# A change to a kernel

A Trainium2 kernel in raw Bass. Each change is traced through the code before it is run; then its result is given, and at the end why.

## The inputs

From the reference program:

~~~python
D_MODEL = 1024
BATCH = 1
SEQ = 512
DEPTH = 1
MEM_LEN = 256
RET_HEADS = 4
RET_HEAD_DIM = 128
RET_WIDTH = RET_HEADS * RET_HEAD_DIM
DIFF_HEADS = 4
DIFF_HALF_DIM = 64
DIFF_V_DIM = 2 * DIFF_HALF_DIM
DIFF_WIDTH = DIFF_HEADS * DIFF_V_DIM
MIX_WIDTH = RET_WIDTH + DIFF_WIDTH
IN_COLS = 4 * RET_WIDTH + 3 * DIFF_WIDTH
MEM_HEADS = 4
MEM_HEAD_DIM = D_MODEL // MEM_HEADS
D_FF = 2816
CHUNK = 128
Q_BLOCK = 128
EPS = 1e-6
NEG_BIG = -1e30
NEG_INF = -1e30
BIG = 1e30
NSA_HEADS = 16
NSA_GROUPS = 4
NSA_HPG = NSA_HEADS // NSA_GROUPS
NSA_DH = 64
NSA_SCALE = NSA_DH ** -0.5
CMP_BLOCK = 32
CMP_STRIDE = 16
CMP_HIDDEN = 128
SEL_BLOCK = 64
SEL_TOPK = 16
N_LOCAL_FORCED = 2
WINDOW = 512
SEL_QBLOCK = 32
WIN_QBLOCK = 128
ML_HEADS = 4
ML_DH = 128
ML_CHUNK = 64
CONV_WIDTH = 4
MEM_DH = 128
MEM_SCALE = MEM_DH ** -0.5
D_FF_2 = -(-8 * D_MODEL // (3 * 256)) * 256
N_BRANCH = 3
NSA_Q = NSA_HEADS * NSA_DH
NSA_KV = NSA_GROUPS * NSA_DH
ML_W = ML_HEADS * ML_DH
def setup_inputs(seed=0):
    out = dict(first_inputs(seed))
    for name, value in second_inputs(seed + 1).items():
        if name != "x":
            out[name + "_2"] = value
    return out
def setup_inputs(seed=0):
    import zlib
    import numpy as np
    out = dict(_drawn_inputs(seed))
    spreads = {}
    factors = {'norm_ffn1': 3.304,
     'ret_norm': 5.545,
     'diff_q_norm': 4.184,
     'diff_k_norm': 4.155,
     'diff_norm': 3.497,
     'norm_mem_q': 8.0,
     'norm_mem_kv': 8.0,
     'mem_q_norm': 8.0,
     'mem_k_norm': 8.0,
     'norm_ffn2': 6.054,
     'cmp_pe_k_2': 64.0,
     'ml_conv_b_2': 28.545,
     'g_mem_2': 5.377,
     'cmp_w1_k_2': 5.018,
     'cmp_w2_k_2': 5.064,
     'cmp_pe_v_2': 8.0,
     'ml_head_g_2': 8.0}
    for name, (base, spread) in spreads.items():
        noise = np.random.default_rng([zlib.crc32(name.encode()), seed]).standard_normal(out[name].shape)
        drawn = base * np.exp(spread * noise) if base else spread * noise
        out[name] = __import__('jax').numpy.asarray(drawn.astype(out[name].dtype))
    for name, factor in factors.items():
        out[name] = (out[name] * factor).astype(out[name].dtype)
    return out
~~~

## The kernel

This version passes the check below. Parts that the changes do not touch are left out, as marked.

~~~python
from contextlib import ExitStack, contextmanager
import numpy as np
import concourse.bass as bass
from concourse import mybir
F32 = mybir.dt.float32
F32R = mybir.dt.float32r
ACT = mybir.ActivationFunctionType
ALU = mybir.AluOpType
AX = mybir.AxisListType
P = 128
D = 1024
T = 512
M = 256
KD = D // P
TT = T // P
MT = M // P
FF = 2816
KF = FF // P
EPS = 1e-6
NEG = -1e30
HEADS = 4
CMP_L, CMP_S, CMP_N = 32, 16, 31
# ... lines 23 to 25 left out
SLOTS = 6
RING = 4
CHUNKS = (4, 7, 4, 7)
EARLY = ((6, (0, 1)), (4, (2, 3)), (1, ()))
G_FFN1, G_MIX, G_MEMQ, G_MEMKV, G_FFN2, G_OUT, G_PRE2, G_MEM2, G_POST2, G_PREF2, G_POSTF2 = range(0, 88, 8)
C_RET, C_DQ, C_DK, C_DN = 88, 89, 90, 91
C_MQ, C_MK = 92, 94
# ... lines 33 to 37 left out
NPAR = C_PE + CMP_L
K_ID, K_ONE, K_BLK = 0, 128, 256
K_BASE = 384
K_CAUS = 0
K_CAUST = 512
K_CUM = 1024
K_CADD = 1536
# ... lines 45 to 48 left out
CLEAR = dict(cleared=1)
# ... lines 50 to 54 left out
OUT_X = dict(products=8, splits=8, highs=8, hhis=KD, hlos=KD, xs=8, squares=8, sums=8)
# ... lines 56 to 58 left out
MEM_NORM = dict(stats=1, free3=1, rcp=1, rinv=1, mems=1)
MIX = dict(products=36, splits=36, highs=36, free0=8, free1=8, free2=7, free3=2, free4=25, free5=25, free6=17, free7=9,
           strips=4, decays=4, scores=48, stats=17, spreads=16, sqs=16, rcp=16, rinv=16, normed=16, negmax=16, exps=32,
           dve=71, probs=16, turned=16, outs=8, gated=3, cats=4, hhis=KD, hlos=KD, plows=3, xs=8, squares=8, sums=8,
# ... lines 63 to 71 stand in the diff
NSA = dict(products=4, splits=4, highs=4, free0=1, free1=1, free2=1, free3=1 + NP, heads=1, twins=1,
           scores=8 + NJ, free4=4 + NP, free5=4 + NP, cmps=4, exps=4 + NJ,
           dve=20 + NJ, probs=4 + NJ, turned=4 + NJ, free6=4 + NP, outs=2, free7=2)
GATES = dict(outs=1, free7=1, gates=1, acts=5, free2=1, dve=4, stats=2, free3=2, turned=1, free6=1)
SPREAD = dict(scores=8, free4=4, free5=4)
ML = dict(products=4, splits=4, highs=4, free0=2, free1=1, free2=1, heads=1, dve=15, convs=2, exps=4, scores=4, free4=2,
          free5=2, outs=1, turned=1, free6=1, free7=1, sqs=1, stats=1, free3=1, rcp=1, rinv=1, cats=1)
MEM2 = dict(products=3, splits=1, highs=1, free0=1, free1=1, free2=1, scores=4, free4=2, free5=2, negmax=4, exps=4,
            dve=4, probs=4, turned=4, free6=4, outs=1, free7=1)
# ... lines 81 to 88 stand in the diff
    (KF // 2, FFN_UP, [8] * 4), (1, FFN_DOWN, [k for k in CHUNKS for _ in range(KD)]),
]
def slots_used(panels):
# ... lines 92 to 98 stand in the diff
        self.turn, self.events = None, {}
    def at(self, name, more=0):
        value = self.base.get(name, 0) + more
        if self.turn is not None and self.events.get(name, 0):
            value = self.turn * self.events[name] + value
        return value
    def past(self, events, turns=1):
        for name, k in events.items():
            self.base[name] = self.base.get(name, 0) + k * turns
        for slot, k in slot_loads(events):
            self.base[f"loads{slot}"] = self.base.get(f"loads{slot}", 0) + k * turns
    @contextmanager
    def turns(self, engine, turns, events):
        with engine.Fori(0, turns) as i:
            self.turn = i
            self.events = {**events, **{f"loads{s}": k for s, k in slot_loads(events)}}
            yield i
        self.turn, self.events = None, {}
        self.past(events, turns)
def build(nc, xT, memT, mem2T, par, con, tab, headtab, w8, w7, w4, gatew, cmpw1, cmpw2, outT):
    with ExitStack() as ctx:
# ... lines 120 to 125 left out
        bank = [ctx.enter_context(nc.psum_tensor(f"bank{b}", [P, 512], F32)) for b in range(8)]
        x = sb("x", KD, T)
        hhi, hlo = sbr("hhi", KD, T), sbr("hlo", KD, T)
        hid = sb("hid", KF, T)
# ... lines 130 to 132 left out
        memh = sb("memh", KD, M)
        slot = [sb(f"slot{s}", KD, P) for s in range(RING)]
        slot += [hid[:, t:t + 2, :].rearrange("p a (b c) -> p (a b) c", c=P) for t in (16, 20)]
        parts = [sbr(f"parts{s}", 2, KD, P) for s in range(2)]
        params = sb("params", NPAR)
# ... lines 138 to 143 left out
        rinv = sb("rinv", T)
        silu = sb("silu", 3, T)
        qs = sb("qs", 2, T)
        ks = sb("ks", 2, T)
        vs = sb("vs", T)
        PT = sb("PT", TT, T)
        sc = sb("sc", 2, T)
        ex = sb("ex", 3, T)
        lanes = sb("lanes", 64)
# ... lines 153 to 162 left out
        big8 = big[:, :].rearrange("p (k t) -> p k t", k=KD)
# ... lines 164 to 169 left out
        sqh = silu[:, 1:3, :]
# ... lines 171 to 178 left out
        gate_rows = hid[0:GATE_COLS, 17, :]
        vb_all = hid[:, 16:18, :].rearrange("p a (b c) -> p (a b) c", c=2 * P)
        rows = hid[:, 18:22, :]
# ... lines 182 to 187 stand in the diff
        negM, emb = big8[:, 0:HEADS, :], big8[:, HEADS:2 * HEADS, :]
        ident, ones, blocks64 = consts[:, K_ID:K_ID + P], consts[:, K_ONE:K_ONE + P], consts[:, K_BLK:K_BLK + P]
        negmax, esum = lanes[:, 0:2], lanes[:, 4:8]
        negmax4, maxs4, vsum = lanes[:, 0:4], lanes[:, 20:24], lanes[:, 24:40]
        ms, root_ms = hp[:, 0:8], hp[:, 8:16]
        nlam, dn_gain, rsm = lanes[:, 8:9], lanes[:, 9:10], lanes[:, 10:14]
# ... lines 194 to 206 left out
        loaded = [sem(f"slot{s}_loaded") for s in range(SLOTS)]
# ... lines 208 to 211 left out
        free = [sem(f"bank{b}_free") for b in range(8)]
        products = sem("panel_products")
        stats = sem("sums_over_partitions")
        scores = sem("scores_made")
        turned = sem("probs_turned")
        outs = sem("attention_out")
        gates_made = sem("gates_made")
        rcp = sem("reciprocal_mean_square")
        spreads = sem("inverse_rms_spread")
        normed = sem("head_normed")
        gated = sem("gate_silus")
        plows = sem("low_parts_by_pool")
        h32s = sem("h_tiles")
        hlos = sem("h_low_parts")
        xs = sem("x_tiles")
        negmaxs = sem("negated_maxima")
        probs = sem("probabilities")
        cmps = sem("shifted_compressed_scores")
        cats = sem("head_outputs")
        mems = sem("memory_normed")
        pads = sem("padding_zeroed")
        dves = sem("vector_steps")
        rinvs = sem("inverse_rms")
        squares = sem("squares")
        sqs = sem("head_squares")
        hhis = sem("h_high_parts")
        exps = sem("exponentials")
        convs = sem("conv_silus")
        acts = sem("scalar_steps")
        sums = sem("square_sums")
        cleared = sem("sum_cleared")
        highs = sem("panel_high_parts")
        splits = sem("panels_split")
# ... lines 245 to 248 left out
        def _(sp):
            n = Counts()
            panel = {8: 0, 7: 0, 4: 0}
            source = {8: w8, 7: w7, 4: w4}
            before = RING
            for phase, (turns, events, ktiles) in enumerate(STREAM):
# ... lines 255 to 260 stand in the diff
                        sp.wait_ge(products, n.at("products", p + 1 - RING))
                        dst, i, d = slot[p % RING][:, :, :], (p - 8) // 5, (p - 8) % 5
                        if p < 8:
                            step = 4 if p < 4 else 3
                            first_v = at + 2 + (0 if p < 4 else 16)
                            src = w8[first_v:first_v + 3 * step + 1:step, :, 2 * (p % 4):2 * (p % 4) + 2, :]
                            src = src.rearrange("h p k c -> p h (k c)")
                            dst = dst.rearrange("p (h k) c -> p h (k c)", h=HEADS)
                        elif p < 28:
                            src = w8[at + (16 + 3 * i + d if d < 2 else 4 * i + (0, 1, 3)[d - 2])]
                        else:
                            src = w8[at + p]
                        sp.dma_start(dst, src).then_inc(loaded[p % RING], 16)
                    panel[8] += 36
                    before = RING
# ... lines 276 to 300 left out
        def _(pool):
# ... lines 302 to 305 left out
            def clear_sum(stat):
                pool.wait_ge(stats, n.at("stats", stat))
                pool.memset(ssum[:, :], 0.0).then_inc(cleared, 1)
            def add_square(k, parity, width=T):
                pool.wait_ge(squares, n.at("squares", k + 1))
                pool.wait_ge(sums, n.at("sums", k))
                pool.tensor_tensor(ssum[:, 0:width], ssum[:, 0:width], sq[:, parity, 0:width],
                                   ALU.add).then_inc(sums, 1)
# ... lines 314 to 318 left out
            def split(nth, j, product=None, kt=KD, load=1):
                if product != "act":
                    pool.wait_ge(loaded[j], 16 * n.at(f"loads{j}", load))
                    pool.wait_ge(products, n.at("products", product))
                w, (high, low) = slot[j][:, 0:kt, :], (parts[nth % 2][:, c, 0:kt, :] for c in range(2))
                if product != "act":
                    pool.tensor_tensor(high, w, nought.unsqueeze(2).to_broadcast([P, KD, P]), ALU.add).then_inc(highs, 1)
                pool.wait_ge(highs, n.at("highs", nth + 1))
                pool.tensor_tensor(low, w, high.bitcast(F32), ALU.subtract).then_inc(splits, 1)
            def split_turns(turns, events, panels, last=None, between=None):
                with n.turns(pool, turns, events) as i:
                    for nth, j in enumerate(panels):
                        split(nth, j, "act" if last is None else last[nth] if nth < 2 else panels[nth - 2] + 1)
                        if nth == 1 and between is not None:
                            between(i)
# ... lines 334 to 357 left out
            def out_product(events):
                cleared_before_turns()
                for q in range(KD):
                    split(q, q % RING, "act")
                    if q >= 2:
                        add_square(q - 2, q % 2)
                for k in range(KD - 2, KD):
                    add_square(k, k % 2)
                n.past(events)
            sum_tiles(0)
            n.past(SQUARES)
# ... lines 369 to 376 stand in the diff
            clear_sum(0)
            pool.wait_ge(cleared, n.at("cleared", 1))
            for p in range(30, 36):
                split(p, p % RING, "act")
                add_square(p - 30, p % 2)
            for k in range(KD - 2, KD):
# ... lines 383 to 390 stand in the diff
            n.past(RESCALE)
            n.past(NORM)
            n.past(GATES)
# ... lines 394 to 396 left out
            pool.wait_ge(free[3], n.at("free3"))
            pool.wait_ge(free[6], n.at("free6"))
            def group_gates(i):
                pool.wait_ge(outs, n.at("outs"))
                pool.wait_ge(probs, n.at("probs"))
# ... lines 402 to 405 left out
                pool.tensor_copy(ggate[:, :, :], gates[:, :, bass.ds(i * 12, 12)]).then_inc(heads, 1)
# ... lines 407 to 418 left out
        def _(pe):
# ... lines 420 to 459 left out
            def emptied(b, more=0):
                pe.wait_ge(free[b], n.at(f"free{b}", more))
            def stat(k, matrix, *sources):
                emptied(3, k)
                width = sources[0].shape[1]
                for a, s in enumerate(sources):
                    mm = pe.matmul(bank[3][:, 0:width], matrix, s, start=(a == 0),
                                   stop=(a == len(sources) - 1))
                mm.then_inc(stats, 1)
# ... lines 469 to 501 left out
            def scores_of(k, lhs, rhs, width):
                b = 4 + k % 2
                emptied(b, k // 2)
                for a in range(len(lhs)):
                    mm = pe.matmul(bank[b][:, 0:width], lhs[a], rhs[a], start=(a == 0), stop=(a == len(lhs) - 1))
                mm.then_inc(scores, 1)
            def turn_probs(k, tile, source, p):
                pe.wait_ge(probs, n.at("probs", p))
                emptied(6, k)
                for b in range(tile):
                    mm = pe.transpose(bank[6][:, b * P:(b + 1) * P], source[:, b * P:(b + 1) * P], ident)
                mm.then_inc(turned, 1)
# ... lines 514 to 522 left out
                for tail in tails:
                    tail()
            pe.wait_ge(consts_loaded, 16)
            n.past(SQUARES)
# ... lines 527 to 534 stand in the diff
                pe.wait_ge(splits, n.at("splits", p + 1))
                for t in range(TT):
                    tokens = slice(t * P, (t + 1) * P)
# ... lines 538 to 540 left out
                    for j in range(2):
                        k = 2 * q + j
                        if ready is not None and t == 0:
                            pe.wait_ge(hhis, ready - KD + k + 1)
# ... lines 545 to 578 left out
            def spread(v, w=1):
                pe.wait_ge(rinvs, n.at("rinv", v + 1))
                for t in range(TT):
                    r = rinv[:, t * P:(t + 1) * P] if w == 2 else root_ms[:, t:t + 1].to_broadcast([P, P])
                    mm = pe.transpose(bank[3][:, t * P:(t + 1) * P], r, ident)
                mm.then_inc(spreads, 1)
# ... lines 585 to 741 left out
            for p in range(30, 36):
                dense(p, 0, 24)
            n.past(MIX)
# ... lines 745 to 783 stand in the diff
            norm()
            n.past(RESCALE)
            norm()
# ... lines 787 to 797 left out
            mm.then_inc(outs, 1)
# ... lines 799 to 994 left out
        def _(act):
# ... lines 996 to 1007 left out
            def root(k):
                act.wait_ge(rcp, n.at("rcp", k + 1))
                act.activation(rinv[:, :], var[:, :], ACT.Sqrt).then_inc(rinvs, 1)
# ... lines 1011 to 1013 left out
            def copy(out, source, b, scale=1.0):
                act.activation(out, source, ACT.Copy, scale=scale).then_inc(free[b], 1)
            def high_part(nth, j, product, load=1, kt=KD):
                act.wait_ge(loaded[j], 16 * n.at(f"loads{j}", load))
                if product is not None:
                    act.wait_ge(products, n.at("products", product))
                act.activation(parts[nth % 2][:, 0, 0:kt, :], slot[j][:, 0:kt, :], ACT.Copy).then_inc(highs, 1)
# ... lines 1021 to 1032 left out
            def x_square(k):
                act.wait_ge(xs, n.at("xs", k + 1))
                square(k, k % 2, x[:, k, :])
# ... lines 1036 to 1108 left out
            def exponential(k, width):
                act.wait_ge(negmaxs, n.at("negmax", k + 1))
                act.activation(ex[:, k % 3, 0:width], sc[:, k % 2, 0:width], ACT.Exp, bias=negmax[:, k % 2:k % 2 + 1],
                               accum_out=esum[:, k % 3:k % 3 + 1]).then_inc(exps, 1)
            def place_turned(k, i, blocks):
                act.wait_ge(turned, n.at("turned", k + 1))
                copy(PT[:, 0:blocks, i * P:(i + 1) * P],
                     bank[6][:, 0:blocks * P].rearrange("p (a b) -> p a b", a=blocks), 6)
            act.wait_ge(x_loaded, 16)
            for k in range(KD):
                square(k, k % 2, x[:, k, :], first=True)
            n.past(SQUARES)
# ... lines 1121 to 1126 stand in the diff
                act.activation(sqh[:, v % 2, :], bank[b][:, :], ACT.Square).then_inc(sqs, 1)
                copy(out, bank[b][:, :], b, gain)
            def head_root(v, w=1):
                act.wait_ge(rcp, n.at("rcp", v + 1))
                if w == 2:
                    act.activation(rinv[:, :].rearrange("p (a b) -> p a b", b=64),
                                   ms[:, 0:8].unsqueeze(2).to_broadcast([P, 8, 64]), ACT.Sqrt).then_inc(rinvs, 1)
                else:
                    act.activation(root_ms[:, 0:4], ms[:, 0:4], ACT.Sqrt).then_inc(rinvs, 1)
            def row_exponentials(i, row):
                act.wait_ge(negmaxs, n.at("negmax", 4 * i + row + 1))
                for m in range(2):
                    a, width = 2 * (row % 2) + m, (row + 1) * P
                    act.activation(exm[a][:, 0:width], scm[a][:, 0:width], ACT.Exp, bias=negmax4[:, a:a + 1],
                                   accum_out=esum[:, a:a + 1]).then_inc(exps, 1)
            def load_decay(i):
                act.dma_start(decay, headtab[i]).then_inc(decays, 16)
            def load_slope(i):
# ... lines 1145 to 1152 stand in the diff
            load_slope(0)
            load_decay(0)
            act.wait_ge(dves, n.at("dve", 2))
            act.wait_ge(stats, n.at("stats", 1))
            act.activation(le, bank[3][:, 0:2], ACT.Exp).then_inc(free[3], 1)
# ... lines 1158 to 1160 left out
            for i in range(HEADS):
                q, k, rq, rk, rg = range(8 + 5 * i, 13 + 5 * i)
                if i >= 1:
# ... lines 1164 to 1167 left out
                    act.wait_ge(outs, n.at("outs", 2 * (i - 1) + 1))
# ... lines 1169 to 1214 left out
            act.wait_ge(outs, n.at("outs", 2 * i + 2))
            head_squares(NORM_R[i], 7, hid[:, i, :], params[:, C_RET:C_RET + 1])
            head_root(NORM_R[i])
            act.wait_ge(normed, n.at("normed", NORM_D[i] + 1))
# ... lines 1219 to 1221 left out
            for p in range(30, 36):
                high_part(p, p % RING, p - 1, load=1 + p // RING)
                x_square(p - 30)
            for k in range(KD - 2, KD):
# ... lines 1226 to 1255 stand in the diff
            act.dma_start(w1c[:, :, :], cmpw1).then_inc(cmp_loaded, 16)
            root(0)
            for k in range(KD):
                act.wait_ge(xs, n.at("xs", k + 1))
# ... lines 1260 to 1262 left out
            act.wait_ge(outs, n.at("outs", 1))
# ... lines 1264 to 1267 left out
            act.wait_ge(free[2], n.at("free2", 1))
# ... lines 1269 to 1411 left out
        def _(dve):
            n = Counts()
            def reciprocal_mean(k, r, scale, eps, width=T):
                dve.wait_ge(stats, n.at("stats", k + 1))
                dve.tensor_scalar(var[:, 0:width], bank[3][:, 0:width], scale, eps, ALU.mult, ALU.add).then_inc(free[3], 1)
                dve.wait_ge(free[3], n.at("free3", k + 1))
                dve.reciprocal(var[:, 0:width], var[:, 0:width]).then_inc(rcp, 1)
                dve.wait_ge(rinvs, n.at("rinv", r + 1))
            def scaled(out, source, gain, width=T):
                return dve.scalar_tensor_tensor(out, source, gain, rinv[:, 0:width], ALU.mult, ALU.mult)
# ... lines 1422 to 1477 left out
            def out_x():
                n.past(CLEAR)
                low_parts(hid)
                for k in range(KD):
                    dve.wait_ge(products, n.at("products", k + 1))
                    dve.tensor_tensor(x[:, k, :], bank[k % 2][:, :], x[:, k, :], ALU.add).then_inc(xs, 1)
                n.past(OUT_X)
# ... lines 1485 to 1493 left out
            def normalise(k, width, gate=None, d_more=0, e_more=0, buffers=(ex[:, 0, :], ex[:, 1, :], ex[:, 2, :])):
# ... lines 1495 to 1500 left out
                if gate is None:
                    dve.tensor_scalar(e, e, r, None, ALU.mult).then_inc(probs, 1)
                else:
                    dve.tensor_scalar(e, e, r, gate, ALU.mult, ALU.mult).then_inc(probs, 1)
            no_mask = tables[:, K_CAUS:K_CAUS + M]
# ... lines 1506 to 1509 left out
            dve.tensor_scalar(tables[:, K_CAUS:K_CAUS + T], tables[:, K_CAUS:K_CAUS + T], -1.0, None, ALU.mult)
            n.past(SQUARES)
            norm(G_FFN1)
            n.past(SQUARES)
# ... lines 1514 to 1519 stand in the diff
                done[0] += 1
                return done[0]
            def inverse_mean(v, scale, eps, w=1):
                dve.wait_ge(stats, n.at("stats", 1 + v + 1))
                s = step(dve.tensor_scalar(ms[:, 0:4 * w], bank[3][:, 0:4 * w], scale, eps, ALU.mult, ALU.add))
                dve.wait_ge(dves, n.at("dve", s))
                dve.reciprocal(ms[:, 0:4 * w], ms[:, 0:4 * w]).then_inc(rcp, 1)
            def spread_scaled(v, tile, copied, count):
                dve.wait_ge(copied, count)
                dve.wait_ge(spreads, n.at("spreads", v + 1))
                dve.tensor_tensor(tile, tile, bank[3][:, :], ALU.mult).then_inc(normed, 1)
            def decayed(i, j):
                dve.wait_ge(scores, n.at("scores", 12 * i + 8 + j + 1))
                dve.tensor_tensor(PTr[:, j, j * P:T], bank[4 + j % 2][:, 0:T - j * P], decay[:, 0:T - j * P],
                                  ALU.mult).then_inc(free[4 + j % 2], 1)
# ... lines 1535 to 1558 left out
            def low_tile(k, nth, count=1):
                dve.wait_ge(hhis, n.at("hhis", nth))
                dve.tensor_tensor(hlo[:, k, :], hid[:, k, :], hhi[:, k, :].bitcast(F32), ALU.subtract).then_inc(hlos, count)
# ... lines 1562 to 1630 left out
            low_tile(3, 8, KD - 4)
            for m in range(KD):
                dve.wait_ge(products, n.at("products", 28 + m + 1))
                dve.tensor_tensor(x[:, m, :], bank[(20 + m) % 3][:, :], x[:, m, :], ALU.add).then_inc(xs, 1)
# ... lines 1635 to 1654 stand in the diff
            ffn_down(G_MEM2)
            reciprocal_mean(0, 0, 1.0 / D, EPS)
            for k in range(KD):
                scaled(x[:, k, :], x[:, k, :], params[:, G_OUT + k:G_OUT + k + 1]).then_inc(xs, 1)
# ... lines 1659 to 1662 left out
            dve.tensor_tensor(ifp[:, :, :], g4[:, :, 48:56],
                              params[:, C_GATEB:C_GATEB + 8].unsqueeze(1).to_broadcast([P, TT, 8]),
                              ALU.add).then_inc(free[2], 1)
            dve.wait_ge(free[2], n.at("free2", 1))
# ... lines 1667 to 1697 left out
                def step(instruction):
                    instruction.then_inc(dves, 1)
                    done[0] += 1
# ... lines 1701 to 1826 left out
TOTAL = {"xs": 1 + 2 * KD + 3 * KD}
# ... lines 1828 to 1860 left out
    I = {k: _np.asarray(v) for k, v in inputs.items()}
# ... lines 1862 to 1867 left out
    w8, w7, w4 = [], [], []
# ... lines 1869 to 1894 left out
    w8.extend(_panels(_np, win, [two(kv(0, g), kv(1, g)) for g in range(GROUPS)]))
# ... lines 1896 to 1951 left out
~~~

## The check

Each version is built for the chip and then run in the instruction-level simulator with its race detector on. The run must end, and the outputs must be finite and agree with the reference within bounds. A version can fail by a data race, a semaphore race, a deadlock, NaN or inf, wrong values, a read of memory that it has not written, or a refusal by the build. The simulator fills memory that was never written with NaN and refuses most reads of bytes that still belong to an earlier tile.

## Change 1, to the kernel above

~~~diff
--- before.py
+++ after.py
@@ -63,9 +63,11 @@
            cleared=1)
 NORM_Q, NORM_K, NORM_D, NORM_R = (0, 3, 7, 11), (1, 5, 9, 13), (2, 6, 10, 14), (4, 8, 12, 15)
 LATE = (0, 1, 2, 4, 5, 6)
-MEM1 = dict(products=6, splits=2, highs=2, free0=2, free1=1, free2=1, stats=2, free3=2, sqs=2, rcp=2, rinv=2,
-            scores=4, free4=2, free5=2, negmax=4, exps=4, dve=4, probs=4, turned=4, free6=4,
-            outs=2, free7=2)
+KV1 = dict(products=16, pieces=2, free0=2, free1=2, free2=2, free3=2, free4=1, free5=1, free6=1, free7=1, sqs=1, rcp=1, rinv=1,
+           turned=1, dve=2)
+MEMA = dict(products=16, splits=16, highs=16, free0=4, free1=4, free2=4, free4=4, free5=4, free6=8, free7=4, stats=4,
+            spreads=4, sqs=4, rcp=4, rinv=4, normed=4, scores=8, negmax=8, dve=20, probs=8, turned=8, outs=8, hhis=KD,
+            hlos=KD, plows=3, xs=8, squares=8, sums=8, cleared=1)
 NJ = 32
 CMP = dict(products=4, splits=4, highs=4, free0=2, free1=2, dve=2, acts=2, stats=2, free3=2, turned=2, free6=2)
 NP = NJ // 2
@@ -81,8 +83,7 @@
 MERGE = dict(products=6, splits=3, highs=3, free0=3, free1=3, dve=2)
 STREAM = [
     (KF // 2, FFN_UP, [8] * 4), (1, FFN_DOWN, [k for k in CHUNKS for _ in range(KD)]),
-    (1, MIX, [8] * 36),
-    (HEADS, MEM1, [8] * 6), (1, OUT_X, [8] * 8),
+    (1, KV1, [8] * 16), (1, MIX, [8] * 36), (1, MEMA, [8] * 16),
     (KF // 2, FFN_UP, [8] * 4), (1, FFN_DOWN, [k for k in CHUNKS for _ in range(KD)]),
     (1, CMP, [8] * 4), (GROUPS, NSA, [8] * 4), (HEADS, ML, [8] * 4), (HEADS, MEM2, [8] * 3),
     (KD, MERGE, [8, 8, 8, 4, 8, 4]), (1, OUT_Z, [8] * 8),
@@ -92,7 +93,8 @@
     return panels if panels <= SLOTS else RING
 def slot_loads(events):
     panels = events.get("products", 0)
-    return [(s, panels // slots_used(panels)) for s in range(slots_used(panels))] if panels else []
+    pieces = panels * events.get("pieces", 1)
+    return [(s, pieces // slots_used(panels)) for s in range(slots_used(panels))] if panels else []
 class Counts:
     def __init__(self):
         self.base = {**{f"free{b}": 1 for b in range(8)}, "cats": 1, "xs": 1}
@@ -182,6 +184,9 @@
         PTr = hid[:, 8:12, :]
         vd = hid[:, 12:16, :]
         vr = big8[:, 0:4, :]
+        km = big8[:, 4:8, :]
+        vm = memh[:, :, :].rearrange("p k m -> p (k m)").rearrange("p (t c) -> p t c", t=MT)
+        gqk = lanes[:, 48:50]
         scm = (sc[:, 0, :], sc[:, 1, :], hid[:, 16, :], hid[:, 17, :])
         exm = (ex[:, 0, :], ex[:, 1, :], ex[:, 2, :], hid[:, 20, :])
         decay = hid[:, 18, :]
@@ -255,6 +260,28 @@
                 c = slots_used(len(ktiles))
                 per = {k: ktiles.count(k) for k in set(ktiles)}
                 first = 0
+                if events is KV1:
+                    for p in range(16):
+                        sp.wait_ge(products, n.at("products", p + 1 - RING))
+                        first_k = panel[8] + 36 + 12 * (p // 4 % 2)
+                        w = 4 * (p // 8)
+                        src = w8[first_k:first_k + 12, :, 2 * (p % 4):2 * (p % 4) + 2, :]
+                        for h in range(2):
+                            part = src[6 * h + w:6 * h + w + 2].rearrange("b p k c -> p b (k c)")
+                            dst = slot[p % RING][:, 4 * h:4 * h + 4, :].rearrange("p (b k) c -> p b (k c)", b=2)
+                            sp.dma_start(dst, part).then_inc(loaded[p % RING], 16)
+                    before = RING
+                    n.past(events)
+                    continue
+                if events is MEMA:
+                    for p in range(16):
+                        sp.wait_ge(products, n.at("products", p + 1 - RING))
+                        src = w8[panel[8] + (6 * (p // 2) + 2 + p % 2 if p < 8 else 16 + p)]
+                        sp.dma_start(slot[p % RING][:, :, :], src).then_inc(loaded[p % RING], 16)
+                    panel[8] += 32
+                    before = RING
+                    n.past(events)
+                    continue
                 if events is MIX:
                     at = panel[8]
                     for p in range(36):
@@ -369,8 +396,9 @@
             n.past(NORM)
             ffn(True)
             n.past(NORM)
+            n.past(KV1)
             for p in range(30):
-                split(p, p % RING, "act" if 10 <= p < 28 else p - 1, load=1 + p // RING)
+                split(p, p % RING, "act" if 10 <= p < 28 else -KV1["products"] if p < 2 else p - 1, load=1 + p // RING)
             for a, k in enumerate(LATE[3:]):
                 pool.wait_ge(hhis, n.at("hhis", LATE.index(k) + 1))
                 pool.tensor_tensor(hlo[:, k, :], hid[:, k, :], hhi[:, k, :].bitcast(F32), ALU.subtract).then_inc(plows, 1)
@@ -383,8 +411,20 @@
                 add_square(k, k % 2)
             n.past(MIX)
             n.past(NORM)
-            split_turns(HEADS, MEM1, (2, 3), (-3, -2))
-            out_product(OUT_X)
+            for p in range(10):
+                split(p, p % RING, "act" if p >= 2 else p - 1, load=1 + p // RING)
+            for a in range(3):
+                pool.wait_ge(hhis, n.at("hhis", a + 4))
+                pool.tensor_tensor(hlo[:, a + 3, :], hid[:, a + 3, :], hhi[:, a + 3, :].bitcast(F32),
+                                   ALU.subtract).then_inc(plows, 1)
+            clear_sum(0)
+            pool.wait_ge(cleared, n.at("cleared", 1))
+            for p in range(10, 16):
+                split(p, p % RING, "act")
+                add_square(p - 10, p % 2)
+            for k in range(KD - 2, KD):
+                add_square(k, k % 2)
+            n.past(MEMA)
             n.past(NORM)
             ffn(True)
             sum_tiles(1)
@@ -527,8 +567,37 @@
             norm()
             n.past(NORM)
             ffn(True)
+            def memory_pass(p):
+                q, at = p % 4, 2 * (p // 4)
+                pe.wait_ge(loaded[p % RING], 16 * n.at(f"loads{p % RING}", 2 + p // RING * 2))
+                if p == 0:
+                    pe.wait_ge(mems, n.at("mems"))
+                for t in range(MT):
+                    if q == 0:
+                        emptied(at + t)
+                    out = bank[at + t][:, :].rearrange("p (a c) -> p a c", a=4)
+                    for j in range(2):
+                        k = 2 * q + j
+                        mm = pe.matmul(out, memh[:, k, t * P:(t + 1) * P], slot[p % RING][:, j::2, :],
+                                       start=(q == 0 and j == 0), stop=(q == 3 and j == 1))
+                mm.then_inc(products, 1)
+            memory_pass(0)
+            memory_pass(1)
             norm()
             n.past(NORM)
+            for p in range(2, 12):
+                memory_pass(p)
+            for b in range(4):
+                emptied(b, 1)
+            for h in range(HEADS):
+                for c in range(2):
+                    for t in range(MT):
+                        mm = pe.transpose(bank[h][:, c * M + t * P:c * M + (t + 1) * P],
+                                          km[:, 2 * (h // 2) + t, (2 * (h % 2) + c) * P:(2 * (h % 2) + c + 1) * P], ident)
+            mm.then_inc(turned, 1)
+            for p in range(12, 16):
+                memory_pass(p)
+            n.past(KV1)
             h_done = n.at("hlos")
             def values(p, banks, ready=None):
                 q, (high, low) = p % 4, (parts[p % 2][:, c, :, :] for c in range(2))
@@ -745,39 +814,127 @@
             norm()
             n.past(NORM)
             h_done = n.at("hlos")
-            with n.turns(pe, HEADS, MEM1):
-                pe.wait_ge(mems, n.at("mems"))
-                emptied(0)
-                for c in range(2):
-                    panel(c, bank[0][:, c * M:(c + 1) * M], memh)
-                def key_sum():
-                    pe.wait_ge(sqs, n.at("sqs", 1))
-                    stat(0, ones, sqh[:, 0, 0:M], sqh[:, 0, M:T])
-                for c in range(2):
-                    emptied(1 + c)
-                    h_panel(c, bank[1 + c][:, :], ready=h_done, between=None if c else key_sum)
-                emptied(0, 1)
-                for c in range(2):
-                    panel(4 + c, lambda t: bank[0][:, t * M + c * P:t * M + (c + 1) * P], memh, True)
-                    if c == 0:
-                        pe.wait_ge(sqs, n.at("sqs", 2))
-                        stat(1, ones, sqh[:, 0, :], sqh[:, 1, :])
-                for b in (1, 2, 0):
-                    emptied(b, 2 if b == 0 else 1)
-                for s in range(TT + 2):
-                    if s < TT:
-                        scores_of(s, [qs[:, c, s * P:(s + 1) * P] for c in range(2)],
-                                  [ks[:, c, 0:M] for c in range(2)], M)
-                    if s >= 2:
-                        turn_probs(s - 2, MT, ex[:, (s - 2) % 3, :], s - 1)
-                emptied(6, 4)
-                for c in range(2):
-                    emptied(7, c)
-                    for j in range(MT):
-                        mm = pe.matmul(bank[7][:, :], vs[:, j * M + c * P:j * M + (c + 1) * P], PT[:, j, :],
-                                       start=(j == 0), stop=(j == MT - 1))
-                    mm.then_inc(outs, 1)
-            out_product(OUT_X)
+            def query(p, a, b):
+                out, (high, low) = bank[p % 2][:, :], (parts[p % 2][:, c, :, :] for c in range(2))
+                if a == 0:
+                    pe.wait_ge(splits, n.at("splits", p + 1))
+                    if p >= 10:
+                        pe.wait_ge(xs, n.at("xs", p - 9))
+                    else:
+                        emptied(p % 2, p // 2)
+                for m in range(a, b):
+                    k = m // 2 if m < 16 else m - 16
+                    if p == 0 and m < 16:
+                        pe.wait_ge(hhis, h_done - KD + k + 1)
+                    elif p == 0:
+                        pe.wait_ge(hlos, h_done - KD + k + 1)
+                    mm = pe.matmul(out, (low if m < 16 and m % 2 else high)[:, k, :], (hhi if m < 16 else hlo)[:, k, :],
+                                   start=(m == 0), stop=(m == 23))
+                if b == 24:
+                    mm.then_inc(products, 1)
+            def query_sums(h):
+                pe.wait_ge(sqs, n.at("sqs", h + 1))
+                pe.wait_ge(normed, n.at("normed", h))
+                for t in range(TT):
+                    for c in range(2):
+                        mm = pe.matmul(bank[3][:, t:t + 1], sqh[:, c, t * P:(t + 1) * P], ones[:, 0:1],
+                                       start=(c == 0), stop=(c == 1))
+                mm.then_inc(stats, 1)
+            def memory_scores(h, pair):
+                pe.wait_ge(normed, n.at("normed", h + 1))
+                emptied(4 + pair, h)
+                for s in range(2):
+                    for c in range(2):
+                        mm = pe.matmul(bank[4 + pair][:, s * M:(s + 1) * M],
+                                       (qs, ks)[h % 2][:, c, (2 * pair + s) * P:(2 * pair + s + 1) * P],
+                                       km[:, h, c * M:(c + 1) * M], start=(c == 0), stop=(c == 1))
+                mm.then_inc(scores, 1)
+            def turn_pair(h, pair):
+                pe.wait_ge(probs, n.at("probs", 2 * h + pair + 1))
+                emptied(6, 2 * h + pair)
+                for j in range(MT):
+                    for s in range(2):
+                        mm = pe.transpose(bank[6][:, j * M + s * P:j * M + (s + 1) * P],
+                                          exm[2 * pair + s][:, j * P:(j + 1) * P], ident)
+                mm.then_inc(turned, 1)
+            def memory_out(h, c):
+                b = (7, 2)[c]
+                emptied(6, 2 * h + 2)
+                emptied(b, h)
+                for j in range(MT):
+                    mm = pe.matmul(bank[b][:, :], vm[:, j, (2 * h + c) * P:(2 * h + c + 1) * P],
+                                   PT[:, 2 * (h % 2) + j, :], start=(j == 0), stop=(j == MT - 1))
+                mm.then_inc(outs, 1)
+            def finished(p, a, b, low_parts=False):
+                out, (high, low) = bank[p % 2][:, :], (parts[p % 2][:, c, :, :] for c in range(2))
+                if a == 0 and not low_parts:
+                    pe.wait_ge(splits, n.at("splits", p + 1))
+                    emptied(p % 2, p // 2)
+                for k in range(a, b):
+                    if low_parts:
+                        if k < 3:
+                            pe.wait_ge(hlos, n.at("hlos", k + 1))
+                        else:
+                            pe.wait_ge(plows, n.at("plows", k - 2))
+                        pe.matmul(out, high[:, k, :], hlo[:, k, :], start=False, stop=False)
+                    else:
+                        pe.wait_ge(hhis, n.at("hhis", k + 1))
+                        pe.matmul(out, high[:, k, :], hhi[:, k, :], start=(k == 0), stop=False)
+                        pe.matmul(out, low[:, k, :], hhi[:, k, :], start=False, stop=False)
+            def last_pair(p):
+                out, (high, low) = bank[p % 2][:, :], (parts[p % 2][:, c, :, :] for c in range(2))
+                for k in (6, 7):
+                    pe.wait_ge(hhis, n.at("hhis", k + 1))
+                    pe.matmul(out, high[:, k, :], hhi[:, k, :], start=False, stop=False)
+                    pe.matmul(out, low[:, k, :], hhi[:, k, :], start=False, stop=False)
+                for k in (6, 7):
+                    emptied((7, 2)[k - 6], HEADS)
+                    mm = pe.matmul(out, high[:, k, :], hlo[:, k, :], start=False, stop=(k == 7))
+                mm.then_inc(products, 1)
+            for b in range(8):
+                emptied(b)
+            query(0, 0, 24)
+            query(1, 0, 24)
+            for h in range(HEADS - 1):
+                a, b = 2 * h + 2, 2 * h + 3
+                query(a, 0, 3)
+                query_sums(h)
+                query(a, 3, 9)
+                spread(h)
+                query(a, 9, 15)
+                memory_scores(h, 0)
+                query(a, 15, 19)
+                memory_scores(h, 1)
+                query(a, 19, 24)
+                query(b, 0, 6)
+                turn_pair(h, 0)
+                query(b, 6, 14)
+                turn_pair(h, 1)
+                query(b, 14, 20)
+                memory_out(h, 0)
+                memory_out(h, 1)
+                query(b, 20, 24)
+            h = HEADS - 1
+            query_sums(h)
+            finished(8, 0, 3)
+            spread(h)
+            finished(8, 3, 6)
+            memory_scores(h, 0)
+            finished(9, 0, 2)
+            memory_scores(h, 1)
+            finished(9, 2, 5)
+            turn_pair(h, 0)
+            finished(9, 5, 6)
+            finished(8, 0, 6, True)
+            turn_pair(h, 1)
+            finished(9, 0, 6, True)
+            memory_out(h, 0)
+            memory_out(h, 1)
+            last_pair(8)
+            last_pair(9)
+            for p in range(10, 16):
+                query(p, 0, 24)
+            n.past(MEMA)
             norm()
             n.past(NORM)
             ffn(True)
@@ -1121,6 +1278,30 @@
             norm(ffn=True)
             ffn_of_memory(1)
             norm()
+            for f in range(2):
+                act.wait_ge(products, n.at("products", 4 * (f + 1)))
+                for t in range(MT):
+                    for a in range(2):
+                        at = 4 * f + 2 * t + a
+                        sq_of = act.activation(hid[:, at // 2, (at % 2) * M:(at % 2 + 1) * M], bank[2 * f + t][:, a * M:(a + 1) * M], ACT.Square,
+                                               accum_out=ms[:, at:at + 1])
+            sq_of.then_inc(sqs, 1)
+            act.wait_ge(rcp, n.at("rcp", 1))
+            act.activation(root_ms, ms, ACT.Sqrt).then_inc(rinvs, 1)
+            act.wait_ge(rinvs, n.at("rinv", 1))
+            for f in range(2):
+                for t in range(MT):
+                    b, at = 2 * f + t, 4 * f + 2 * t
+                    act.activation(km[:, b, 0:M], bank[b][:, 0:M], ACT.Copy, scale=root_ms[:, at:at + 1])
+                    copy(km[:, b, M:2 * M], bank[b][:, M:2 * M], b, root_ms[:, at + 1:at + 2])
+            act.wait_ge(turned, n.at("turned", 1))
+            for h in range(HEADS):
+                copy(km[:, h, :], bank[h][:, :], h)
+            act.wait_ge(products, n.at("products", 16))
+            for f in range(2):
+                for t in range(MT):
+                    copy(vm[:, t, f * 512:(f + 1) * 512], bank[4 + 2 * f + t][:, :], 4 + 2 * f + t)
+            n.past(KV1)
             def head_squares(v, b, out, gain):
                 if v >= 2:
                     act.wait_ge(stats, n.at("stats", v))
@@ -1145,8 +1326,8 @@
                 act.dma_start(strip, headtab[HEADS + i]).then_inc(strips, 16)
             def high_tile(k):
                 act.activation(hhi[:, k, :], hid[:, k, :], ACT.Copy).then_inc(hhis, 1)
-            def dense_high(p):
-                if p == 10:
+            def dense_high(p, since=10):
+                if p == since:
                     act.wait_ge(splits, n.at("splits", p))
                 high_part(p, p % RING, p - 1, load=1 + p // RING)
             act.wait_ge(products, n.at("products"))
@@ -1226,30 +1407,55 @@
                 x_square(k)
             n.past(MIX)
             norm()
-            with n.turns(act, HEADS, MEM1) as i:
-                act.wait_ge(products, n.at("products", 2))
-                act.wait_ge(stats, n.at("stats"))
-                act.activation(sqh[:, 0, :], bank[0][:, :], ACT.Square).then_inc(sqs, 1)
-                root(0)
+            def query_tiles(h):
                 for c in range(2):
-                    act.wait_ge(products, n.at("products", c + 3))
-                    act.wait_ge(stats, n.at("stats", 1))
-                    mm = act.activation(sqh[:, c, :], bank[1 + c][:, :], ACT.Square)
-                mm.then_inc(sqs, 1)
-                root(1)
-                act.wait_ge(products, n.at("products", 6))
-                copy(vs[:, :], bank[0][:, :], 0)
-                for s in range(TT + 2):
-                    if s < TT:
-                        exponential(s, M)
-                    if s >= 2:
-                        place_turned(s - 2, s - 2, MT)
-                for c in range(2):
-                    act.wait_ge(outs, n.at("outs", c + 1))
-                    copy(hid[:, bass.ds(i * 2 + c, 1), :].rearrange("p a t -> p (a t)"), bank[7][:, :], 7)
+                    p = 2 * h + c
+                    act.wait_ge(products, n.at("products", p + 1))
+                    if c == 0 and h >= 1:
+                        act.wait_ge(stats, n.at("stats", h))
+                    made = act.activation(sqh[:, c, :], bank[c][:, :], ACT.Square)
+                    if c == 1:
+                        made.then_inc(sqs, 1)
+                    copy((qs, ks)[h % 2][:, c, :], bank[c][:, :], c, gqk[:, c:c + 1])
+                    dense_high(p + 2, 2)
+                head_root(h)
+            def memory_exponentials(h, pair):
+                act.wait_ge(negmaxs, n.at("negmax", 2 * h + pair + 1))
+                for s in range(2):
+                    a = 2 * pair + s
+                    made = act.activation(exm[a][:, 0:M], bank[4 + pair][:, s * M:(s + 1) * M], ACT.Exp,
+                                          bias=negmax4[:, a:a + 1], accum_out=esum[:, a:a + 1])
+                made.then_inc(free[4 + pair], 1)
+            def place_pair(h, pair):
+                act.wait_ge(turned, n.at("turned", 2 * h + pair + 1))
+                copy(PT[:, 2 * (h % 2):2 * (h % 2) + 2, pair * M:(pair + 1) * M],
+                     bank[6][:, :].rearrange("p (j n) -> p j n", j=MT), 6)
+            for h in range(HEADS):
+                query_tiles(h)
+                if h == HEADS - 1:
+                    for k in range(3):
+                        high_tile(k)
+                if h >= 1:
+                    for c in range(2):
+                        act.wait_ge(outs, n.at("outs", 2 * h - 1 + c))
+                        copy(hid[:, 2 * h - 2 + c, :], bank[(7, 2)[c]][:, :], (7, 2)[c])
+                if h == HEADS - 1:
+                    for k in range(3, 6):
+                        high_tile(k)
+                memory_exponentials(h, 0)
+                memory_exponentials(h, 1)
+                place_pair(h, 0)
+                place_pair(h, 1)
+            for c in range(2):
+                act.wait_ge(outs, n.at("outs", 7 + c))
+                act.activation(hhi[:, 6 + c, :], bank[(7, 2)[c]][:, :], ACT.Copy).then_inc(hhis, 1)
             act.dma_start(memh[:, :, :], mem2T).then_inc(mem_loaded, 16)
-            n.past(CLEAR)
-            out_product(hid, free[7], n.at("free7"), OUT_X, x_square)
+            for p in range(10, 16):
+                high_part(p, p % RING, p - 1, load=1 + p // RING)
+                x_square(p - 10)
+            for k in range(KD - 2, KD):
+                x_square(k)
+            n.past(MEMA)
             norm(ffn=True)
             ffn_of_memory(2)
             act.wait_ge(products, n.at("products"))
@@ -1514,6 +1720,12 @@
             ffn_up()
             ffn_down(G_MEMKV)
             norm(G_MIX)
+            dve.tensor_tensor(gqk, params[:, C_MQ:C_MQ + 2], params[:, C_MK:C_MK + 2], ALU.mult).then_inc(dves, 1)
+            dve.wait_ge(sqs, n.at("sqs", 1))
+            dve.tensor_scalar(ms, ms, 1.0 / M, EPS, ALU.mult, ALU.add).then_inc(dves, 1)
+            dve.wait_ge(dves, n.at("dve", 2))
+            dve.reciprocal(ms, ms).then_inc(rcp, 1)
+            n.past(KV1)
             done = [0]
             def step(instruction):
                 instruction.then_inc(dves, 1)
@@ -1635,20 +1847,50 @@
             assert done[0] == MIX["dve"], done
             n.past(MIX)
             norm(G_MEMQ)
-            with n.turns(dve, HEADS, MEM1):
-                reciprocal_mean(0, 0, 1.0 / M, EPS, M)
+            done[0] = 0
+            def memory_maxima(h, pair):
+                at = slice(2 * pair, 2 * pair + 2)
+                dve.wait_ge(scores, n.at("scores", 2 * h + pair + 1))
+                s = step(dve.tensor_reduce(maxs4[:, at], bank[4 + pair][:, :].rearrange("p (s m) -> p s m", s=2),
+                                           AX.X, ALU.max))
+                dve.wait_ge(dves, n.at("dve", s))
+                dve.tensor_scalar(negmax4[:, at], maxs4[:, at], -1.0, None, ALU.mult).then_inc(negmaxs, 1)
+            def memory_probs(h, pair):
+                at = slice(2 * pair, 2 * pair + 2)
+                dve.wait_ge(free[4 + pair], n.at(f"free{4 + pair}", h + 1))
+                s = step(dve.reciprocal(rsm[:, at], esum[:, at]))
+                dve.wait_ge(dves, n.at("dve", s))
+                for a in (2 * pair, 2 * pair + 1):
+                    made = dve.tensor_scalar(exm[a][:, 0:M], exm[a][:, 0:M], rsm[:, a:a + 1], None, ALU.mult)
+                made.then_inc(probs, 1)
+            for h in range(HEADS):
+                dve.wait_ge(stats, n.at("stats", h + 1))
+                s = step(dve.tensor_scalar(ms[:, 0:4], bank[3][:, 0:4], 1.0, M * EPS, ALU.mult, ALU.add))
+                dve.wait_ge(dves, n.at("dve", s))
+                dve.reciprocal(ms[:, 0:4], ms[:, 0:4]).then_inc(rcp, 1)
+                dve.wait_ge(spreads, n.at("spreads", h + 1))
                 for c in range(2):
-                    last = scaled(ks[:, c, 0:M], bank[0][:, c * M:(c + 1) * M], params[:, C_MK + c:C_MK + c + 1], M)
-                last.then_inc(free[0], 1)
-                reciprocal_mean(1, 1, 1.0, M * EPS)
-                for c in range(2):
-                    scaled(qs[:, c, :], bank[1 + c][:, :], params[:, C_MQ + c:C_MQ + c + 1]).then_inc(free[1 + c], 1)
-                for s in range(TT + 1):
-                    if s < TT:
-                        masked_scores(s, M, no_mask)
-                    if s >= 1:
-                        normalise(s - 1, M)
-            out_x()
+                    dve.wait_ge(free[c], n.at(f"free{c}", h + 1))
+                    q = (qs, ks)[h % 2][:, c, :]
+                    made = dve.tensor_tensor(q, q, bank[3][:, :], ALU.mult)
+                made.then_inc(normed, 1)
+                memory_maxima(h, 0)
+                memory_maxima(h, 1)
+                memory_probs(h, 0)
+                memory_probs(h, 1)
+                if h == HEADS - 1:
+                    for k in range(3):
+                        low_tile(k, k + 1, 1 if k < 2 else KD - 2)
+            for c in range(2):
+                dve.wait_ge(hhis, n.at("hhis", 7 + c))
+                b = (7, 2)[c]
+                dve.tensor_tensor(hlo[:, 6 + c, :], bank[b][:, :], hhi[:, 6 + c, :].bitcast(F32),
+                                  ALU.subtract).then_inc(free[b], 1)
+            for m in range(KD):
+                dve.wait_ge(products, n.at("products", 8 + m + 1))
+                dve.tensor_tensor(x[:, m, :], bank[m % 2][:, :], x[:, m, :], ALU.add).then_inc(xs, 1)
+            assert done[0] == MEMA["dve"], done
+            n.past(MEMA)
             norm(G_FFN2)
             n.past(SQUARES)
             ffn_up()
~~~

### Trace

1. Hunks in order.
 - Dicts: MEM1 goes; KV1 (16 products, `pieces=2`) and MEMA (16 products) arrive.
 - STREAM: KV1, MIX, MEMA replace MIX, MEM1, OUT_X. `slot_loads` multiplies by pieces.
 - Views: `km` = big8[4:8], `vm` over memh, `gqk` = lanes[48:50].
 - SP: KV1 loads two DMAs per slot; MEMA loads one.
 - Pool: MIX splits 0 and 1 wait on products −16; MEMA adds splits, plows and square sums.
 - PE: `memory_pass` on banks 0-7, key transposes, then queries on banks 0/1, sums and spreads on 3, scores on 4/5, turns on 6, outs on 7/2.
 - ACT: KV1 squares, roots and copies; `dense_high(since)`; MEMA tiles, exponentials and high parts.
 - DVE: `gqk`, key mean, MEMA maxima, probabilities, low parts and x sums.

2. KV1 loads. Is the load count right? 16·2 = 32 pieces over 4 slots gives 8 per slot. `memory_pass(p)` waits for 2 + 2·(p//4): 2 for p=0, 4 for p=4, 8 for p=15. Each wait needs every DMA issued so far on that slot, so partial completions cannot meet it. SP reissues a slot only after `products` p+1−4. Panel indices: p=0 takes panels 36..47, halves 0-1 and 6-7 (keys of heads 0, 1); p=15 takes 48.., w=4 (values of heads 2, 3). Slot index is 4h+2b+k, and `j::2` picks one k for four column blocks, matching an output of [P,4,128]. MEMA reads 6·(p//2)+2+p%2, then 16+p = 24..31, and adds 32. The indices agree.

3. KV1 banks. p=0..3 write banks 0,1; p=4..7 write 2,3; 8..11 write 4,5; 12..15 write 6,7. Banks 0-3 get two ACT copies each, matching free0..3=2. Transposes wait for `emptied(b, 1)`. ACT waits `turned` before rewriting `km`, and `products` 16 before writing `vm` over memh, whose last reader is pass 15. `ms` goes ACT, `sqs`, DVE, `dves` 2, reciprocal, `rcp`, ACT Sqrt, then ACT waits on its own `rinvs` before using `root_ms`. That chain is complete.

4. Passes 0 and 1 now precede PE's `norm()`. `emptied(0)` and `emptied(1)` cover banks only if an increment of `free` covers every reader in the preceding down projection. Those lines are left out. In the printed OUT_X and MIX code the x additions increment `xs` only, so this point stays open and is not used as a finding.

5. MIX splits 0, 1: product count base−16 means every product before KV1 is done, so parts[0] and parts[1] are free. KV1 never reads parts. This is enough.

6. MEMA panels. p=0,1: Pool waits product −1 and 0. p=2: ACT waits `splits` 2 and product 1. p=9: product 8, the last reader of parts[1]. p=10: product 9, made by `last_pair(8)`. The Pool "act" splits wait on `highs`. No part is overwritten early.

7. Head order, deadlock question. At h=0 PE runs query 0, 1. ACT copies bank 0, makes panel 2, copies bank 1, makes panel 3, then waits `rcp` 1. PE needs panel 2 and free0+1 for `query(2,0,3)`, both given, then sums; DVE gives `rcp`; ACT gives `rinvs`; spread, `normed`, scores, maxima, exponentials, turns, outs follow. At h=1 ACT copies outs 1, 2, made before product 4. At h=3 ACT needs product 8, and `query(7,20,24)` supplies it after `memory_out(2,*)`. `finished(8,3,6)` needs hhis 4..6, which ACT gives after outs 5, 6. No cycle appears.

8. Counts: free0/1 = 4; free4/5 = 4; free6 = 8; free7/free2 = three copies plus one DVE subtraction = 4; hlos = 1+1+6; DVE steps 5 per head = 20. They match.

9. WAR checks. `sqh` is rewritten after `stats` h. `qs` at h=2 follows the scores of head 0. `esum` and `exm` of the next head follow `negmax` and `turned`. `hhi[0]` is written at h=3 after product 8, past the last query that reads hhi. Bank 3 sums at h wait `normed` h. All held.

10. The high parts of hid in ACT: are their reads ordered behind hid's writes? The writer is `copy(hid[:, 2 * h - 2 + c, :], ...)`, the reader `act.activation(hhi[:, k, :], hid[:, k, :], ACT.Copy)`. For k=0..3 the writes happen at h=1 and h=2. PE's `memory_out(2, c)` waits free 7/2 at base+2, and product 8 follows it, which ACT waits on before `high_tile(0)`. Those four are ordered.

11. For k=4, 5 the writes are at h=3: copy to hid[4] (increments free[7]), copy to hid[5] (increments free[2]), then at once `high_tile(3)`, `high_tile(4)`, `high_tile(5)`. ACT waits on neither free[7] nor free[2] in between; the only waits are `outs` 5 and 6, which precede the copies. So hid[4] is read with no completion wait after its write on the same pipelined engine, and hid[5] likewise.

12. Does queue order close it? The Trainium skill's PSUM page calls the ScalarE queue strict FIFO, which concerns start order. Its VectorE page reports a same-engine read after write seen stale with no semaphore, a ScalarE accumulator used as the next scale included, and says one intervening DVE operation removes the measured staleness. Here hid[4] has two instructions between and hid[5] has two, so real data would probably be right, yet no semaphore orders the pair. The kernel waits on its own engine elsewhere: `act.wait_ge(rinvs, n.at("rinv", 1))` after the Sqrt, Pool's `highs` and `sums`, DVE's `dves`. The removed call `out_product(hid, free[7], n.at("free7"), ...)` handed ACT exactly such a count for hid, and nothing printed replaces it.

13. Tiles 6, 7: hhi comes straight from banks 7/2, DVE subtracts after hhis 7, 8, and PE waits `emptied(., 4)`. Pool and DVE low parts of 0..5 wait on `hhis`. Tail x sums: p=10 waits xs 1, the addition of product 9 from bank 0. Ordered.

14. Weighing: indices, counts and the key algebra (gain product on queries, M·EPS with unscaled sums) hold. The unordered access is the ACT read of hid[4] and hid[5] after ACT's own copies; it exists on every run, and a detector that asks for a semaphore there would report it. Step 4 is a second possible race. The forecast is a data race, with doubt about whether in-order ACT instructions satisfy the detector.

Verdict before the run: it fails with a data race (chance of passing: 42 in 100).

### Result

The version failed with a data race.

~~~text
RaceCondition: Single-core race (core 0)
READ(hid) without proper synchronization with prior op WRITE(hid) which is Activation instruction #422, but this READ is only synchronized with Activation instructions through #415.
Prior Instruction I-8944 : ACT Activation wait:S[attention_out]>=13 out=[dt.float32@hid_set+2048:[[11264, 128], [1, 512]]] in=[dt.float32@bank7_set:[[512, 128], [1, 512]], 0, 1, 0] func=ActivationFunctionType.Copy  update:S[bank7_free]++1
Current Instruction I-8948 : ACT Activation out=[dt.float32r@hhi_set+2048:[[4096, 128], [1, 512]]] in=[dt.float32@hid_set+2048:[[11264, 128], [1, 512]], 0, 1, 0] func=ActivationFunctionType.Copy  update:S[h_high_parts]++1
~~~

## Trying a fix

Step 11 found this: I-8944 (#422) writes `hid` tile 4 from bank 7 (offset 2048 is 4·512), and I-8948, synchronized only through #415, is `high_tile(4)`. Tile 5 from bank 2 has the same gap. ACT must await its third counts on `free[7]` and `free[2]`.

~~~diff
--- before.py
+++ after.py
@@ -1441,4 +1441,6 @@
                         copy(hid[:, 2 * h - 2 + c, :], bank[(7, 2)[c]][:, :], (7, 2)[c])
                 if h == HEADS - 1:
+                    act.wait_ge(free[7], n.at("free7", 3))
+                    act.wait_ge(free[2], n.at("free2", 3))
                     for k in range(3, 6):
                         high_tile(k)
~~~

By h=3 the copies of heads 0, 1 and 2 have raised each bank's count by three, so the two waits cover tiles 4 and 5 exactly. Both counts come from ACT's own earlier copies, so no cycle arises; the fourth increments, DVE's subtractions, follow `hhis` 7 and 8 and so the waits. The remaining risk is a later fault that the stop hid, in the tail of MEMA or in the left-out second half. Chance of passing: 86 in 100.

The patched version passed the check.

The run confirms the two waits: the race is gone and no further fault shows, though the patched version was not run on a chip. The patch cures the fault and keeps the change. Both waits stand ahead of `high_tile(3)`, which needs neither, and `high_tile(4)` also waits for the tile 5 copy, so that overlap is given up. Each wait could stand directly before its own tile. No run tested either wait alone.

## Why change 1 failed

The rule comes from the message: program order on one engine does not order a read after a write; a wait that covers the write's completion does, directly or through another engine. Before the change, `free[7]` and its count were handed to ACT's `out_product`, likely as that guard.

Chip harm is unclear. The Trainium skill's VectorE page measured stale same-engine reads and says one intervening DVE op removes them. Here two ACT instructions intervene between each copy and its read, and no chip run is shown for this kernel.

The trace in hindsight. The forecast of a data race was right. Step 11 decided it by naming hid[4] and hid[5]; the message confirms hid[4]. Step 10 explains why `high_tile(3)` passed: product 8 follows `memory_out(2, c)`, which waits for free 7/2 at base+2. Recounts agree with steps 2 and 8: 8 loads per slot, 20 DVE steps, free7/free2 of 4, hlos 1+1+6. The doubt in step 14 about in-order ACT instructions is settled: the detector wants a semaphore. Step 4 rests on left-out lines; the patched version keeps those two early passes unchanged and passed, so the simulator raised no race there.

To carry over. When a raw Bass change moves a read behind a write of the same tile on one engine, check that a wait or an explicit drain between them covers the write's completion, directly or through another engine. Check each tile index, since earlier tiles may be covered through another engine and the latest ones not.
